# A change to a kernel

A Trainium2 kernel in Tile for eight cores. Each change is traced through the code before it is run; then its result is given, and at the end why.

## The inputs

From the reference program:

~~~python
D_MODEL = 1024
BATCH = 1
SEQ = 512
DEPTH = 1
GRID_W = 64
NA_HEADS = 8
NA_HEAD_DIM = 64
NA_WIDTH = NA_HEADS * NA_HEAD_DIM
NA_WIN_ROWS = 8
NA_WIN_COLS = 16
DIFF_HEADS = 4
DIFF_HEAD_DIM = 64
DIFF_V_DIM = 2 * DIFF_HEAD_DIM
DIFF_QK = DIFF_HEADS * 2 * DIFF_HEAD_DIM
DIFF_WIDTH = DIFF_HEADS * DIFF_V_DIM
MIX_WIDTH = NA_WIDTH + DIFF_WIDTH
IN_WIDTH = 3 * NA_WIDTH + 2 * DIFF_QK + DIFF_WIDTH
IN_SPLITS = (NA_WIDTH, 2 * NA_WIDTH, 3 * NA_WIDTH, 3 * NA_WIDTH + DIFF_QK, 3 * NA_WIDTH + 2 * DIFF_QK)
ATTN_BLOCK = 128
T5_BUCKETS = 32
T5_MAX_DIST = 128
PEER_HEADS = 8
PEER_NKEYS = 128
PEER_N = PEER_NKEYS * PEER_NKEYS
PEER_DKEY = 256
PEER_TOPK = 16
PEER_CHUNK = 128
LN_EPS = 1e-5
DN_ALPHA = (2.0 * DEPTH) ** 0.25
DN_BETA = (8.0 * DEPTH) ** -0.25
NEG_BIG = -1e30
kernel_name = "hybrid_natten_diffattn_peer_encoder"
_drawn_inputs = setup_float32
def setup_float32(seed: int = 0) -> dict:
    key = jax.random.key(0)
    ks = jax.random.split(key, 24)
    nrm = jax.random.normal
    f32 = jnp.float32
    d = D_MODEL
    return {
        "x": nrm(ks[0], (BATCH, SEQ, d), f32),
        "c": nrm(ks[1], (BATCH, d), f32),
        "w_ada": nrm(ks[2], (DEPTH, d, 6 * d), f32) * (0.2 * d ** -0.5),
        "b_ada": nrm(ks[3], (DEPTH, 6 * d), f32) * 0.01,
        "w_in": nrm(ks[4], (DEPTH, d, IN_WIDTH), f32) * d ** -0.5,
        "w_out": nrm(ks[5], (DEPTH, MIX_WIDTH, d), f32) * (MIX_WIDTH ** -0.5 * DN_BETA),
        "na_rpb": nrm(ks[6], (DEPTH, NA_HEADS, 2 * NA_WIN_ROWS - 1, 2 * NA_WIN_COLS - 1), f32) * 0.1,
        "t5_bias": nrm(ks[7], (T5_BUCKETS, DIFF_HEADS), f32) * 0.1,
        "lambda_q1": nrm(ks[8], (DEPTH, DIFF_HEAD_DIM), f32) * 0.1,
        "lambda_k1": nrm(ks[9], (DEPTH, DIFF_HEAD_DIM), f32) * 0.1,
        "lambda_q2": nrm(ks[10], (DEPTH, DIFF_HEAD_DIM), f32) * 0.1,
        "lambda_k2": nrm(ks[11], (DEPTH, DIFF_HEAD_DIM), f32) * 0.1,
        "diff_subln": 1.0 + 0.02 * nrm(ks[12], (DEPTH, DIFF_V_DIM), f32),
        "ln1_g": 1.0 + 0.02 * nrm(ks[13], (DEPTH, d), f32),
        "ln1_b": 0.02 * nrm(ks[14], (DEPTH, d), f32),
        "w_query": nrm(ks[15], (DEPTH, d, PEER_HEADS * PEER_DKEY), f32) * d ** -0.5,
        "sub_keys": nrm(ks[16], (DEPTH, 2, PEER_NKEYS, PEER_DKEY // 2), f32) * (PEER_DKEY // 2) ** -0.5,
        "expert_down": nrm(ks[17], (DEPTH, PEER_N, d), f32) * d ** -0.5,
        "expert_up": nrm(ks[18], (DEPTH, PEER_N, d), f32) * DN_BETA,
        "ln2_g": 1.0 + 0.02 * nrm(ks[19], (DEPTH, d), f32),
        "ln2_b": 0.02 * nrm(ks[20], (DEPTH, d), f32),
    }
def setup_float32(seed=0):
    import zlib
    import numpy as np
    out = dict(_drawn_inputs(seed))
    spreads = {}
    factors = {'na_rpb': 2.71,
     'lambda_k1': 4.971,
     'lambda_q2': 5.427,
     'diff_subln': 2.797,
     'ln2_g': 2.835,
     'ln2_b': 2.949}
    for name, (base, spread) in spreads.items():
        noise = np.random.default_rng([zlib.crc32(name.encode()), seed]).standard_normal(out[name].shape)
        drawn = base * np.exp(spread * noise) if base else spread * noise
        out[name] = __import__('jax').numpy.asarray(drawn.astype(out[name].dtype))
    for name, factor in factors.items():
        out[name] = (out[name] * factor).astype(out[name].dtype)
    return out
def setup_inputs():
    return {k: jnp.asarray(v).astype(jnp.bfloat16) for k, v in setup_float32(0).items()}
~~~

## The kernel

This version passes the check below.

~~~python
import math
import numpy as np
import ml_dtypes
from concourse import mybir
import concourse.bass as bass
BF = mybir.dt.bfloat16
F32 = mybir.dt.float32
I32 = mybir.dt.int32
AF = mybir.ActivationFunctionType
ALU = mybir.AluOpType
AX = mybir.AxisListType
GROUPS = [list(range(8))]
DN_ALPHA = 2.0 ** 0.25
LAMBDA_INIT = 0.8 - 0.6 * math.exp(0.0)
LN_EPS = 1e-5
NEG = -1e30
CAND = [(0, 1, 16), (1, 1, 8), (2, 2, 5), (4, 4, 3), (8, 8, 1)]
NCAND = sum(n * w for _, n, w in CAND)
def input_shard_spec():
    sh = ("core_a", "core_b", "hbm")
    return {
        "c": (None, sh),
        "w_ada": (None, sh, None),
        "expert_down": (None, sh, None),
        "expert_up": (None, sh, None),
    }
def _t5_onehot():
    rel = np.arange(1024) - 511
    n = np.abs(rel)
    large = 8 + sum((n >= b).astype(int) for b in (12, 16, 23, 32, 46, 64, 91))
    bucket = np.where(rel > 0, 16, 0) + np.where(n < 8, n, large)
    return (np.arange(32)[:, None] == bucket[None, :]).astype(ml_dtypes.bfloat16)
def _const_bf():
    ident = np.eye(128)
    c = np.arange(64)
    start = np.clip(c - 8, 0, 48)
    valid = (c[None, :] >= start[:, None]) & (c[None, :] < start[:, None] + 16)
    mask = np.where(valid, 0.0, NEG)
    mask = np.concatenate([mask[::-1], mask[::-1]], 0)
    z = np.zeros((128, 240))
    z[np.arange(128), 112 + np.arange(128) % 16] = 1.0
    i16 = np.broadcast_to(np.repeat(np.arange(16.0), 64), (128, 1024))
    return (np.concatenate([ident, ident[::-1], mask, z], 1).astype(ml_dtypes.bfloat16), i16.astype(ml_dtypes.bfloat16))
def _const_i32():
    p = np.arange(128)
    comb = 0.5 * ((p[:, None] % 64) == (p[None, :] % 64))
    comb16 = 0.125 * ((p[:, None] % 16) == (p[None, :] % 16))
    f = np.concatenate([np.eye(128), comb, comb16], 1).astype(np.float32).view(np.int32)
    rev = np.broadcast_to(127 - np.arange(128), (128, 128))
    code = []
    for a0, n, w in CAND:
        for a in range(a0, a0 + n):
            for b in range(w):
                code.append(255 - (16 * a + b))
    code = np.broadcast_to(np.array(code), (128, NCAND))
    return np.concatenate([f, rev, code], 1).astype(np.int32)
def kernel(tc, ins, outs):
    nc = tc.nc
    V, S, G, T = nc.vector, nc.scalar, nc.gpsimd, nc.tensor
    ET = mybir.EngineType
    cb, c16 = _const_bf()
    d_bf = nc.inline_tensor(cb, name="k_cbf")
    d_i16 = nc.inline_tensor(c16, name="k_i16")
    d_i32 = nc.inline_tensor(_const_i32(), name="k_ci32")
    d_t5 = nc.inline_tensor(_t5_onehot(), name="k_t5")
    tab = np.zeros((8, 2), np.float32)
    for r in range(8):
        tab[r] = (1.0, 0.0) if r % 2 == 0 else (0.0, -1.0)
    d_tab = nc.inline_tensor(tab, name="k_tab")
    s_rpb = nc.dram_tensor("s_rpb", [16, 128], BF, kind="Internal")
    s_t5 = nc.dram_tensor("s_t5", [1, 1024], BF, kind="Internal")
    s_x1 = nc.dram_tensor("s_x1", [64, 1024], F32, kind="Internal")
    s_mod = nc.dram_tensor("s_mod", [48, 128], F32, kind="Internal")
    def after(later, earlier):
        tc.add_manual_dep(later.ins if hasattr(later, "ins") else later,
                          (earlier.ins if hasattr(earlier, "ins") else earlier).name,
                          mybir.DependencyInfo(mybir.DependencyClass.Sync, mybir.DependencyReason.DATA),
                          reason="order of the loads")
    with tc.sbuf_pool(name="big", bufs=1) as BIG, tc.sbuf_pool(name="sm", bufs=1) as P, \
            tc.psum_pool(name="ps", bufs=1) as PS, tc.manual_schedule(engines={ET.SP, ET.DVE, ET.Pool, ET.PE, ET.Activation}):
        KB = 1024
        def psA(dtype=F32, shape=(128, 512)):
            return PS.tile(list(shape), dtype, name="psA", tag="A", bufs=6)
        def psB(dtype=F32, shape=(128, 512)):
            return PS.tile(list(shape), dtype, name="psB", tag="B", bufs=2)
        def at(kb, shape, dtype, name):
            return BIG.tile(shape, dtype, name=name, offset=int(kb * KB))
        x_sb = at(0, [128, 4, 1024], BF, "x_sb")
        xn = at(8, [128, 4, 1024], BF, "xn")
        hT = at(16, [128, 8, 512], BF, "hT")
        wa_a = at(24, [128, 2048], BF, "wa_a")
        wa_b = at(28, [128, 4096], BF, "wa_b")
        win = at(36, [128, 8, 448], BF, "win")
        wout = at(68, [128, 8, 1024], BF, "wout")
        wq = at(84, [128, 8, 2048], BF, "wq")
        dnT = at(116, [128, 8, 2048], BF, "dnT")
        every = at(148, [128, 8, 8, 64], BF, "every")
        up = at(0, [128, 16, 1024], BF, "up")
        act = at(40, [128, 16, 512], BF, "act")
        Gr = [at(kb, [128, 8, 256], BF, f"Gr{q}") for q, kb in enumerate((56, 60, 72, 76))]
        iota = at(32, [128, 128, 16], BF, "iota")
        oA = [at(84 + 4 * q, [128, 128, 16], BF, f"oA{q}") for q in range(4)]
        oB = [at(100 + 4 * q, [128, 128, 16], BF, f"oB{q}") for q in range(4)]
        Gs = [at(156 + 4 * q, [128, 8, 16, 16], BF, f"Gs{q}") for q in range(4)]
        modga = at(112, [128, 8, 16], F32, "modga")
        modgb = at(113, [128, 8, 32], F32, "modgb")
        recvN = at(170, [64, 8, 64], BF, "recvN")
        recvD = at(166, [64, 8, 128], F32, "recvD")
        cbf = P.tile([128, 560], BF, name="cbf")
        NCI = 512 + NCAND
        ci = P.tile([128, NCI], I32, name="ci")
        onehot = at(64, [32, 1024], BF, "onehot")
        c_sb = P.tile([128, 1], BF, name="c_sb")
        pad = P.tile([16, 128], BF, name="pad")
        t5c = P.tile([32, 1], BF, name="t5c")
        half_t = P.tile([128, 8], F32, name="half_t")
        ident, flip, mask = cbf[:, 0:128], cbf[:, 128:256], cbf[:, 256:320]
        zsel = cbf[:, 320:560]
        i16 = at(36, [128, 16, 64], BF, "i16")
        identf = ci[:, 0:128].bitcast(F32)
        comb = ci[:, 128:256].bitcast(F32)
        comb16 = ci[:, 256:384].bitcast(F32)
        rev, code = ci[:, 384:512], ci[:, 512:]
        for n in range(4):
            nc.sync.dma_start(out=x_sb[:, n, :], in_=ins["x"][0].rearrange("(n p) d -> p n d", p=128)[:, n, :])
        nc.scalar.dma_start(out=c_sb[:], in_=ins["c"][:, :].rearrange("o p -> p o"))
        nc.scalar.dma_start(out=onehot[:], in_=d_t5[:, :])
        nc.sync.dma_start(out=wa_a[:], in_=ins["w_ada"][0][:, 0:2048])
        b48 = P.tile([48, 128], BF, name="b48")
        nc.scalar.dma_start(out=b48[:], in_=ins["b_ada"][0].rearrange("(r c) -> r c", c=128))
        pid = nc.partition_id()
        head = pid // 2
        G.memset(pad[:], 0.0)
        nc.gpsimd.dma_start(out=t5c[:], in_=ins["t5_bias"][:, bass.ds(head, 1)])
        nc.gpsimd.dma_start(out=pad[0:15, 48:79], in_=ins["na_rpb"][0].rearrange("h r c -> r h c")[:, bass.ds(pid, 1), :])
        G.memset(half_t[:], -0.5)
        nc.gpsimd.dma_start(out=s_rpb[:, :], in_=pad[:])
        nc.sync.dma_start(out=cbf[:], in_=d_bf[:, :])
        wv = ins["w_in"][0].rearrange("(k p) e -> p k e", p=128)
        win_dma = []
        def load_win(j, base):
            win_dma.append(nc.sync.dma_start(out=win[:, :, 64 * j:64 * j + 64],
                                             in_=wv[:, :, bass.ds(pid * 64 + base, 64)]))
        load_win(1, 1536)
        load_win(3, 2048)
        load_win(0, 0)
        load_win(2, 512)
        for h in range(2):
            win_dma.append(nc.sync.dma_start(out=wa_b[:, 2048 * h:2048 * h + 2048],
                                             in_=ins["w_ada"][0][:, 2048 + 2048 * h:4096 + 2048 * h]))
        load_win(4, 1024)
        win_dma.append(nc.sync.dma_start(out=win[:, :, 320:448], in_=wv[:, :, bass.ds(head * 128 + 2560, 128)]))
        with tc.collective(replica_groups=GROUPS, shared_outs=[modga[:], modgb[:], recvN[:], recvD[:], every[:]], sems=5) as cc:
            mv = P.tile([128, 4, 2], F32, name="mv")
            st = P.tile([128, 4, 2, 6], F32, name="st")
            rstd = P.tile([128, 4], F32, name="rstd")
            def xstats(n):
                for h in range(2):
                    V.bn_stats(st[:, n, h, :], x_sb[:, n, 512 * h:512 * h + 512])
                V.bn_aggr(mv[:, n, :], st[:, n].rearrange("p a b -> p (a b)"))
            xstats(0)
            ex = P.tile([128, 1], F32, name="ex")
            S.activation(ex[:], c_sb[:], AF.Exp, scale=-1.0)
            V.tensor_scalar_add(ex[:], ex[:], 1.0)
            V.reciprocal(ex[:], ex[:])
            V.tensor_mul(ex[:], ex[:], c_sb[:])
            sc = P.tile([128, 2], BF, name="sc")
            V.tensor_copy(sc[:, 0:1], ex[:])
            V.tensor_sub(sc[:, 1:2], ex[:], sc[:, 0:1])
            xstats(1)
            t5r = at(66, [1, 1024], BF, "t5r")
            for h in range(2):
                pp = psA(shape=(1, 512))
                T.matmul(pp[:], t5c[:], onehot[:, 512 * h:512 * h + 512], start=True, stop=True)
                S.copy(t5r[:, 512 * h:512 * h + 512], pp[:])
            nc.scalar.dma_start(out=s_t5[:, :], in_=t5r[:])
            warm = psB()
            def keep_warm(n):
                for _ in range(n):
                    T.matmul(warm[:], x_sb[:, 0, 0:128], x_sb[:, 0, 0:512], start=True, stop=True)
            def gemv(w, n, name):
                mps = psA(shape=(128, n, 2))
                for j in range(n):
                    T.matmul(mps[:, j, :], w[:, 128 * j:128 * j + 128], sc[:], start=(j == 0), stop=(j == n - 1))
                modl = P.tile([128, n], F32, name=name)
                return modl, V.reduce_sum(modl[:], mps[:], axis=AX.X)
            keep_warm(4)
            nb = P.tile([128, 2], F32, name="nb")
            xstats(2)
            V.tensor_scalar_add(rstd[:, 0:2], mv[:, 0:2, 1], LN_EPS)
            G.tensor_tensor(rstd[:, 0:2], rstd[:, 0:2], half_t[:, 0:2], ALU.pow)
            modl_a, _ = gemv(wa_a, 16, "modl_a")
            xstats(3)
            hold = V.tensor_scalar_add(rstd[:, 2:4], mv[:, 2:4, 1], LN_EPS)
            G.tensor_tensor(rstd[:, 2:4], rstd[:, 2:4], half_t[:, 2:4], ALU.pow)
            V.scalar_tensor_tensor(nb[:], mv[:, 0:2, 0], -1.0, rstd[:, 0:2], ALU.mult, ALU.mult)
            for d in win_dma[4:]:
                after(d, hold)
            inc = cc.remote_dma_broadcast_einops(modga[:], modl_a[:], remote_sem=cc.sems[0], repeat="R p f -> S p R f")
            cc.wait_inc(cc.sems[0], inc, acquire=[modga[:]])
            for n in range(2):
                S.activation(xn[:, n, :], x_sb[:, n, :], AF.Identity, scale=rstd[:, n:n + 1], bias=nb[:, n:n + 1])
            for n in range(2, 4):
                V.tensor_scalar(xn[:, n, :], x_sb[:, n, :], mv[:, n, 0:1], rstd[:, n:n + 1], ALU.subtract, ALU.mult)
            mod = P.tile([128, 48], F32, name="mod")
            modp1 = P.tile([128, 48], F32, name="modp1")
            bT = P.tile([128, 48], F32, name="bT")
            pb = psA(BF, (128, 48))
            T.transpose(pb[:], b48[:], ident[0:48, 0:48])
            S.copy(bT[:], pb[:])
            keep_warm(7)
            pts = [psA(BF, (128, 2, 512)) for _ in range(4)]
            for n in (0, 2, 3, 1):
                for dt in range(8):
                    T.transpose(pts[dt // 2][:, dt % 2, 128 * n:128 * n + 128], xn[:, n, 128 * dt:128 * dt + 128], ident)
            V.reduce_sum(mod[:, 0:16], modga[:].rearrange("p r f -> p f r"), axis=AX.X)
            V.tensor_tensor(mod[:, 0:16], mod[:, 0:16], bT[:, 0:16], ALU.add)
            V.tensor_scalar_add(modp1[:, 0:16], mod[:, 0:16], 1.0)
            for dt in range(8):
                pt = pts[dt // 2][:, dt % 2, :]
                if dt not in (2, 3):
                    V.tensor_scalar(hT[:, dt, :], pt, modp1[:, 8 + dt:9 + dt], mod[:, dt:dt + 1], ALU.mult, ALU.add)
                else:
                    S.activation(hT[:, dt, :], pt, AF.Identity, scale=modp1[:, 8 + dt:9 + dt], bias=mod[:, dt:dt + 1])
            TZ = P.tile([128, 896], BF, name="TZ")
            nc.gpsimd.dma_start(out=TZ[:], in_=bass.AP(s_t5, 0, [[1, 128], [1, 896]]))
            BB = P.tile([128, 14, 64], BF, name="BB")
            for h in range(2):
                nc.gpsimd.dma_start(out=BB[64 * h:64 * h + 64], in_=bass.AP(s_rpb, h * 128, [[1, 64], [128, 14], [1, 64]]))
            lams = P.tile([128, 4, 64], BF, name="lams")
            for j, nm in enumerate(("lambda_q1", "lambda_k1", "lambda_q2", "lambda_k2")):
                nc.gpsimd.dma_start(out=lams[:, j, :], in_=ins[nm][0:1, :].broadcast_to([128, 64]))
            tabs = P.tile([128, 2], F32, name="tabs")
            nc.gpsimd.dma_start(out=tabs[:], in_=d_tab[bass.ds(pid, 1), :].broadcast_to([128, 2]))
            sub = P.tile([64, 128], BF, name="sub")
            nc.gpsimd.dma_start(out=sub[:], in_=ins["diff_subln"][0:1, :].broadcast_to([64, 128]))
            subf = P.tile([64, 128], F32, name="subf")
            G.tensor_scalar_mul(subf[:], sub[:], 1.0 - LAMBDA_INIT)
            BBf = BB[:].rearrange("p u c -> p (u c)")
            def bias(m, qt):
                if m == 0:
                    o = 64 * (6 - 2 * qt)
                    return BBf[:, o:o + 512]
                return TZ[:, 128 * (3 - qt):128 * (3 - qt) + 512]
            ednv = ins["expert_down"][0].rearrange("(i p) d -> p i d", p=128)
            wov = ins["w_out"][0].rearrange("(k p) e -> p k e", p=128)
            wqv = ins["w_query"][0].rearrange("(k p) e -> p k e", p=128)
            bulk = list(win_dma)
            def load(out, in_, depth=2):
                i = nc.sync.dma_start(out=out, in_=in_)
                after(i, bulk[-depth])
                bulk.append(i)
            dnr = {}
            def load_dn(g):
                dnr[g] = at((44, 48, 52, 56, 60, 0, 4, 8)[g], [128, 2, 1024], BF, f"dnr{g}")
                load(dnr[g][:], ednv[:, 2 * g:2 * g + 2, :])
            keys = P.tile([128, 2, 128], BF, name="keys")
            rows = {}
            load_dn(0)
            nc.sync.dma_start(out=ci[:], in_=d_i32[:, :])
            for g in range(1, 4):
                load_dn(g)
            for nm in ("ln1_g", "ln1_b"):
                rows[nm] = P.tile([128, 512], BF, name="row_" + nm)
                for hf in range(2):
                    nc.sync.dma_start(out=rows[nm][64 * hf:64 * hf + 64, :],
                                      in_=ins[nm][0:1, 512 * hf:512 * hf + 512].broadcast_to([64, 512]))
            xo = P.tile([128, 512], BF, name="xo")
            xv = ins["x"][0].rearrange("(q r a) d -> r q a d", q=4, r=8)
            for hf in range(2):
                nc.sync.dma_start(out=xo[64 * hf:64 * hf + 64, :], in_=xv[bass.ds(pid, 1), :, :, 512 * hf:512 * hf + 512])
            for h in range(4):
                load(wout[:, 2 * h:2 * h + 2, :], wov[:, 2 * h:2 * h + 2, :])
            load_dn(4)
            load_dn(5)
            for c0 in (0, 1024):
                for h in range(8):
                    load(wq[:, h, c0:c0 + 1024], wqv[:, h, c0:c0 + 1024], depth=3 if c0 == 0 and h < 2 else 4)
                    if c0 == 0 and h == 1:
                        load_dn(6)
                    if c0 == 0 and h == 3:
                        load_dn(7)
                if c0 == 0:
                    nc.sync.dma_start(out=keys[:], in_=ins["sub_keys"][0].rearrange("p n k -> n p k"))
            qk = at(156, [128, 2, 512], BF, "qk")
            vN = P.tile([128, 4, 64], BF, name="vN")
            vD = P.tile([128, 4, 128], BF, name="vD")
            for j in range(2):
                pp = psA()
                for dt in range(8):
                    T.matmul(pp[:], win[:, dt, 128 * j:128 * j + 128], hT[:, dt, :], start=(dt == 0), stop=(dt == 7))
                if j == 0:
                    S.activation(qk[:, j, :], pp[:], AF.Copy, scale=0.125)
                else:
                    V.tensor_copy(qk[:, j, :], pp[:])
            nm = P.tile([128, 8], F32, name="nm")
            rs_ = P.tile([128, 8], F32, name="rs_")
            rl = P.tile([128, 8], F32, name="rl")
            oN = at(171, [128, 4, 64], BF, "oN")
            oD = at(160, [128, 4, 128], F32, "oD")
            tiles = [(1, qt) for qt in range(4)] + [(0, qt) for qt in range(4)]
            pst, ptt = {}, {}
            def att_s(t):
                m, qt = tiles[t]
                sl = slice(64 * m, 64 * m + 64)
                pp = psA()
                T.matmul(pp[:], qk[sl, 0, 128 * qt:128 * qt + 128], qk[sl, 1, :], start=True, stop=False)
                T.matmul(pp[:], flip, bias(m, qt), start=False, stop=True)
                V.reduce_max(nm[:, t:t + 1], pp[:], axis=AX.X, negate=True)
                pst[t] = at(64 + t % 2, [128, 512], BF, f"pS{t}")
                S.activation(pst[t][:], pp[:], AF.Exp, bias=nm[:, t:t + 1], accum_out=rs_[:, t:t + 1])
            def att_t(t):
                pt = psA(BF, (128, 4, 128))
                for kt in range(4):
                    T.transpose(pt[:, kt, :], pst[t][:, 128 * kt:128 * kt + 128], ident)
                ptt[t] = at(66 + t % 2, [128, 4, 128], BF, f"pT{t}")
                V.tensor_copy(ptt[t][:], pt[:])
                V.reciprocal(rl[:, t:t + 1], rs_[:, t:t + 1])
                if tiles[t][0]:
                    V.tensor_scalar_mul(rl[:, t:t + 1], rl[:, t:t + 1], fac[:])
            def att_o(t):
                m, qt = tiles[t]
                w = 128 if m else 64
                v = vD if m else vN
                po = psA(shape=(128, w))
                for kt in range(4):
                    T.matmul(po[:], ptt[t][:, kt, :], v[:, kt, :], start=(kt == 0), stop=(kt == 3))
                S.activation((oD if m else oN)[:, qt, :], po[:], AF.Copy, scale=rl[:, t:t + 1])
            def vproj(n):
                pp = psA(shape=(128, 192))
                for dt in range(8):
                    T.matmul(pp[:], hT[:, dt, 128 * n:128 * n + 128], win[:, dt, 256:448], start=(dt == 0), stop=(dt == 7))
                V.tensor_copy(vN[:, n, :], pp[:, 0:64])
                S.copy(vD[:, n, :], pp[:, 64:192])
            def row_gates():
                pm = psB(shape=(48, 128))
                T.matmul(pm[:], modp1[:], identf, start=True, stop=True)
                mrow = P.tile([48, 128], F32, name="mrow")
                S.copy(mrow[:], pm[:])
                nc.gpsimd.dma_start(out=s_mod[:, :], in_=mrow[:])
            def load_gate_a():
                for hf in range(2):
                    nc.gpsimd.dma_start(out=gate_a[64 * hf:64 * hf + 64, :],
                                        in_=bass.AP(s_mod, 2 * 1024 + 512 * hf, [[0, 64], [1, 512]]))
            def load_gate_f():
                nc.gpsimd.dma_start(out=gate_f[:], in_=bass.AP(s_mod, 5 * 1024, [[128, 8], [0, 16], [1, 128]]))
            gate_a = P.tile([128, 512], F32, name="gate_a")
            gate_f = P.tile([128, 128], F32, name="gate_f")
            def down_t(i, dve=False, ps=psB):
                t = dnr[i // 2]
                pt = ps(BF, (128, 8, 128))
                for dt in range(8):
                    T.transpose(pt[:, dt, :], t[:, i % 2, 128 * dt:128 * dt + 128], ident)
                (V.tensor_copy if dve else S.copy)(dnT[:, :, 128 * i:128 * i + 128], pt[:])
            lp = P.tile([128, 2, 64], F32, name="lp")
            ls = P.tile([128, 2], F32, name="ls")
            le = P.tile([128, 2], F32, name="le")
            lam = P.tile([128, 1], F32, name="lam")
            def lam_a():
                V.tensor_tensor(lp[:, 0, :], lams[:, 0, :], lams[:, 1, :], ALU.mult)
                V.tensor_tensor(lp[:, 1, :], lams[:, 2, :], lams[:, 3, :], ALU.mult)
                V.reduce_sum(ls[:], lp[:], axis=AX.X)
                S.activation(le[:], ls[:], AF.Exp)
            def lam_b():
                V.tensor_sub(lam[:], le[:, 0:1], le[:, 1:2])
                V.tensor_scalar_add(lam[:], lam[:], LAMBDA_INIT)
                V.scalar_tensor_tensor(fac[:], lam[:], tabs[:, 1:2], tabs[:, 0:1], ALU.mult, ALU.add)
            fac = P.tile([128, 1], F32, name="fac")
            od = at(156, [64, 4, 128], F32, "od")
            sq = at(158, [64, 4, 128], F32, "sq")
            ms = P.tile([64, 4], F32, name="ms")
            odn = P.tile([64, 4, 128], BF, name="odn")
            rd = recvD[:].rearrange("p (h m) e -> p h m e", m=2)
            def mod_b():
                modl_b, _ = gemv(wa_b, 32, "modl_b")
                inc = cc.remote_dma_broadcast_einops(modgb[:], modl_b[:], remote_sem=cc.sems[4], repeat="R p f -> S p R f")
                cc.wait_inc(cc.sems[4], inc, acquire=[modgb[:]])
            def mod_c():
                V.reduce_sum(mod[:, 16:48], modgb[:].rearrange("p r f -> p f r"), axis=AX.X)
                V.tensor_tensor(mod[:, 16:48], mod[:, 16:48], bT[:, 16:48], ALU.add)
                V.tensor_scalar_add(modp1[:, 16:48], mod[:, 16:48], 1.0)
            ods = at(162, [64, 4, 128], F32, "ods")
            mod_b()
            for t in range(11):
                if t < 8:
                    att_s(t)
                if t == 0:
                    lam_a()
                if t in (1, 2):
                    vproj(2 * t - 2)
                    vproj(2 * t - 1)
                if t == 2:
                    lam_b()
                    V.tensor_tensor(BB[:], BB[:], mask.unsqueeze(1).broadcast_to([128, 14, 64]), ALU.add)
                if 2 <= t <= 9:
                    att_t(t - 2)
                if t >= 3:
                    att_o(t - 3)
                if t == 6:
                    inc2 = cc.remote_dma_broadcast_einops(recvD[:], oD[:], remote_sem=cc.sems[2],
                                                          rearrange="R (S a) q e -> S (q a) R e", strict_dest=True, sizes={"a": 16})
                    cc.wait_inc(cc.sems[2], inc2, acquire=[recvD[:]])
                    load_gate_a()
                if t == 4:
                    mod_c()
                if t == 5:
                    row_gates()
                if t == 9:
                    V.tensor_tensor(od[:], rd[:, :, 0, :], rd[:, :, 1, :], ALU.add)
                    V.tensor_tensor(sq[:], od[:], od[:], ALU.mult)
                    G.tensor_tensor(ods[:], od[:], subf[:].unsqueeze(1).broadcast_to([64, 4, 128]), ALU.mult)
                    V.reduce_sum(ms[:], sq[:], axis=AX.X)
                    V.tensor_scalar(ms[:], ms[:], 1.0 / 128, LN_EPS, ALU.mult, ALU.add)
                if 3 <= t <= 8:
                    down_t(t - 3, t % 2 == 0)
                if t == 10:
                    inc1 = cc.remote_dma_broadcast_einops(recvN[:], oN[:], remote_sem=cc.sems[1],
                                                          rearrange="R (S a) q e -> S (q a) R e", strict_dest=True, sizes={"a": 16})
                    cc.wait_inc(cc.sems[1], inc1, acquire=[recvN[:]])
            G.tensor_tensor(ms[:], ms[:], half_t[0:64, 0:4], ALU.pow)
            V.tensor_tensor(odn[:], ods[:], ms[:].unsqueeze(2).broadcast_to([64, 4, 128]), ALU.mult)
            G.iota(iota[:], pattern=[[1, 128], [0, 16]], base=0, channel_multiplier=0, allow_small_or_imprecise_dtypes=True)
            load_gate_f()
            for i in range(6, 11):
                down_t(i, False, psB if i < 9 else psA)
            mixT = P.tile([128, 8, 64], BF, name="mixT")
            rNf = recvN[:].rearrange("p r e -> p (r e)")
            for j0 in (4, 0):
                pt = psA(BF, (128, 4, 64))
                for j in range(j0, j0 + 4):
                    src = rNf[:, 128 * j:128 * j + 128] if j < 4 else odn[:, j - 4, :]
                    T.transpose(pt[:, j - j0, :], src, ident[0:64, 0:64])
                V.tensor_copy(mixT[:, j0:j0 + 4, :], pt[:])
            py = psA()
            for dt in (4, 5, 6, 7, 0, 1, 2, 3):
                for hf in range(2):
                    T.matmul(py[64 * hf:64 * hf + 64, :], mixT[:, dt, :], wout[:, dt, 512 * hf:512 * hf + 512],
                             start=(dt == 4), stop=(dt == 3))
            epsr = P.tile([1, 130], F32, name="epsr")
            G.memset(epsr[:, 0:1], 0.0)
            G.memset(epsr[:, 1:2], LN_EPS)
            G.memset(epsr[:, 2:130], 1.0)
            def ln_stats(y, tg, cmat, first, fill=None):
                st_ = P.tile([128, 6], F32, name="st" + tg)
                mv_ = P.tile([128, 2], F32, name="mv" + tg)
                pc = psA(shape=(128, 2))
                T.matmul(pc[:], epsr[:, 2:130], epsr[:, 0:2], start=True, stop=False)
                V.bn_stats(st_[:], y)
                V.bn_aggr(mv_[:], st_[:])
                V.scalar_tensor_tensor(mv_[:, 1:2], mv_[:, 0:1], mv_[:, 0:1], mv_[:, 1:2], ALU.mult, ALU.add)
                if fill is not None:
                    fill()
                T.matmul(pc[:], cmat, mv_[:], start=False, stop=True)
                cm = P.tile([128, 2], F32, name="cm" + tg)
                V.tensor_copy(cm[:], pc[:])
                rs = P.tile([128, 1], F32, name="rs" + tg)
                V.scalar_tensor_tensor(rs[:], cm[:, 0:1], cm[:, 0:1], cm[:, 1:2], ALU.mult, ALU.subtract, reverse1=True)
                G.tensor_tensor(rs[:], rs[:], half_t[:, 0:1], ALU.pow)
                first(cm)
                return cm, rs
            y1 = at(162, [128, 512], F32, "y1")
            V.tensor_tensor(y1[:], py[:], gate_a[:], ALU.mult)
            V.scalar_tensor_tensor(y1[:], xo[:], DN_ALPHA, y1[:], ALU.mult, ALU.add)
            def dummies(n):
                pw = psB()
                for _ in range(n):
                    T.matmul(pw[:], wout[:, 0, 0:128], wout[:, 0, 0:512], start=True, stop=True)
            def fill1():
                down_t(11)
                down_t(12)
                dummies(2)
            def fill2():
                down_t(13)
                down_t(14)
                dummies(4)
            cm, rs = ln_stats(y1[:], "1", comb, lambda cm: V.scalar_tensor_tensor(
                y1[:], y1[:], cm[:, 0:1], rows["ln1_g"][:], ALU.subtract, ALU.mult), fill1)
            x1 = P.tile([128, 512], F32, name="x1")
            V.scalar_tensor_tensor(x1[:], y1[:], rs[:], rows["ln1_b"][:], ALU.mult, ALU.add)
            cm, rs = ln_stats(x1[:], "2", comb, lambda cm: None, fill2)
            xn1 = at(164, [128, 512], F32, "xn1")
            V.tensor_scalar(xn1[:], x1[:], cm[:, 0:1], rs[:], ALU.subtract, ALU.mult)
            keysT = P.tile([128, 2, 128], BF, name="keysT")
            pk = psB(BF, (128, 2, 128))
            for p_ in range(2):
                T.transpose(pk[:, p_, :], keys[:, p_, :], ident)
            S.copy(keysT[:], pk[:])
            down_t(15)
            dummies(1)
            pth = [psA(shape=(128, 2, 128)) for _ in range(2)]
            for b in (0, 2, 1, 3):
                T.transpose(pth[b // 2][:, b % 2, :], xn1[:, 128 * b:128 * b + 128], identf)
            h32 = at(160, [128, 8, 64], F32, "h32")
            hhi = P.tile([128, 8, 64], BF, name="hhi")
            hlo = P.tile([128, 8, 64], BF, name="hlo")
            for out in (hhi, h32):
                for dt in (0, 2, 4, 6, 1, 3, 5, 7):
                    src = pth[dt % 4 // 2][:, dt % 2, 64 * (dt // 4):64 * (dt // 4) + 64]
                    if dt % 4 < 2:
                        V.tensor_scalar(out[:, dt, :], src, modp1[:, 32 + dt:33 + dt], mod[:, 24 + dt:25 + dt], ALU.mult, ALU.add)
                    else:
                        S.activation(out[:, dt, :], src, AF.Identity, scale=modp1[:, 32 + dt:33 + dt], bias=mod[:, 24 + dt:25 + dt])
                if out is hhi:
                    inc3 = cc.remote_dma_broadcast_einops(every[:], hhi[:], remote_sem=cc.sems[3], repeat="R p d t -> S p R d t")
                    cc.wait_inc(cc.sems[3], inc3, acquire=[every[:]])
            V.tensor_sub(hlo[:], h32[:], hhi[:])
        eupv = ins["expert_up"][0].rearrange("(i p) d -> p i d", p=128)
        up_dma = []
        for g in range(8):
            i = nc.sync.dma_start(out=up[:, 2 * g:2 * g + 2, :], in_=eupv[:, 2 * g:2 * g + 2, :])
            after(i, bulk[-2])
            bulk.append(i)
            up_dma.append(i)
            if g == 1:
                nc.sync.dma_start(out=i16[:], in_=d_i16[:, :])
        x1r = P.tile([128, 4, 128], F32, name="x1r")
        for hf in range(2):
            nc.sync.dma_start(out=s_x1[:, 512 * hf:512 * hf + 512], in_=x1[64 * hf:64 * hf + 64, :])
        for q in range(4):
            nc.sync.dma_start(out=x1r[:, q, :], in_=bass.AP(s_x1, 16 * 1024 * q, [[128, 8], [1024, 16], [1, 128]]))
        for nm_ in ("ln2_g", "ln2_b"):
            rows[nm_] = P.tile([128, 128], BF, name="row_" + nm_)
            nc.sync.dma_start(out=rows[nm_][:], in_=bass.AP(ins[nm_].tensor if hasattr(ins[nm_], "tensor") else ins[nm_], 0, [[128, 8], [0, 16], [1, 128]]))
        recvP = [at(116 + 2 * q, [128, 1024], BF, f"recvP{q}") for q in range(4)]
        fin = [at(124 + 2 * q, [128, 1024], BF, f"fin{q}") for q in range(4)]
        with tc.collective(replica_groups=GROUPS, shared_outs=[g[:] for g in Gr], sems=4) as cc2:
            def down(i, mid=None):
                pp = psA()
                for dt in range(8):
                    if dt == 4 and mid is not None:
                        mid()
                    T.matmul(pp[:], dnT[:, dt, 128 * i:128 * i + 128], every[:, :, dt, :], start=(dt == 0), stop=(dt == 7))
                S.activation(act[:, i, :].rearrange("p (q r a) -> p r q a", q=4, r=8), pp[:].rearrange("p (r q a) -> p r q a", r=8, q=4),
                             AF.Gelu)
            qhi = at(80, [128, 16, 64], BF, "qhi")
            qlo = at(82, [128, 16, 64], BF, "qlo")
            sp = at(64, [128, 8, 128], I32, "sp")
            spf = sp[:].bitcast(F32)
            tops = P.tile([128, 8, 16], F32, name="tops")
            pqs = {}
            def query(g, part):
                if part == 0:
                    pqs[g] = psB(shape=(128, 8, 64))
                pq = pqs[g]
                for h8 in range(8):
                    hp = 8 * g + h8
                    for dt in range(8):
                        mi = T.matmul(pq[:, h8, :], wq[:, dt, 128 * hp:128 * hp + 128], (hhi, hlo)[part][:, dt, :],
                                      start=(part == 0 and h8 == 0 and dt == 0), stop=(part == 1 and h8 == 7 and dt == 7))
                if g == 0 and part == 0:
                    after(up_dma[0], mi)
                if part == 1:
                    S.copy(qhi[:, 8 * g:8 * g + 8, :], pq[:])
                    V.tensor_tensor(qlo[:, 8 * g:8 * g + 8, :], pq[:], qhi[:, 8 * g:8 * g + 8, :], ALU.subtract)
            def scores(g):
                pS = psA(shape=(128, 4, 128))
                for hq2 in range(2):
                    for p_ in range(2):
                        for par in range(2):
                            hp = ((2 * g + hq2) * 2 + par) * 2 + p_
                            o = pS[64 * par:64 * par + 64, hq2 * 2 + p_, :]
                            T.matmul(o, qhi[:, hp, :], keysT[:, p_, :], start=True, stop=False)
                            T.matmul(o, qlo[:, hp, :], keysT[:, p_, :], start=False, stop=True)
                V.scalar_tensor_tensor(sp[:, 4 * g:4 * g + 4, :], pS[:].bitcast(I32), -128,
                                       rev.unsqueeze(1).broadcast_to([128, 4, 128]),
                                       ALU.bitwise_and, ALU.bitwise_or)
            def top16(g):
                for j in range(4 * g, 4 * g + 4):
                    V.max(tops[:, j, 0:8], spf[:, j, :])
                    V.match_replace(spf[:, j, :], tops[:, j, 0:8], spf[:, j, :], -3.0e38)
                    V.max(tops[:, j, 8:16], spf[:, j, :])
            query(0, 0)
            query(0, 1)
            query(1, 0)
            scores(0)
            top16(0)
            query(1, 1)
            down(0)
            scores(1)
            top16(1)
            down(1)
            down(2)
            topi = tops[:].bitcast(I32)
            idi = P.tile([128, 8, 16], I32, name="idi")
            V.tensor_scalar(idi[:], topi, 127, 127, ALU.bitwise_and, ALU.bitwise_xor)
            idf = P.tile([128, 4, 2, 16], BF, name="idf")
            V.tensor_copy(idf[:], idi[:].rearrange("p (h q) k -> p h q k", q=2))
            tv = tops[:].rearrange("p (h q) k -> p h q k", q=2)
            cand = P.tile([128, 4, NCAND], F32, name="cand")
            pos = 0
            for a0, n, w in CAND:
                o = cand[:, :, pos:pos + n * w].rearrange("p h (a b) -> p h a b", a=n)
                V.tensor_tensor(o, tv[:, :, 0, a0:a0 + n].unsqueeze(3).broadcast_to([128, 4, n, w]),
                                tv[:, :, 1, 0:w].unsqueeze(2).broadcast_to([128, 4, n, w]), ALU.add)
                pos += n * w
            cci = cand[:].bitcast(I32)
            V.scalar_tensor_tensor(cci, cci, -256, code.unsqueeze(1).broadcast_to([128, 4, NCAND]),
                                   ALU.bitwise_and, ALU.bitwise_or)
            best = P.tile([128, 4, 16], F32, name="best")
            for j in range(4):
                V.max(best[:, j, 0:8], cand[:, j, :])
                V.match_replace(cand[:, j, :], best[:, j, 0:8], cand[:, j, :], -3.0e38)
                V.max(best[:, j, 8:16], cand[:, j, :])
            cdi = P.tile([128, 2, 64], I32, name="cdi")
            bi = best[:].bitcast(I32).rearrange("p h k -> p (h k)")
            V.tensor_scalar(cdi[:, 0, :], bi, 255, 255, ALU.bitwise_and, ALU.bitwise_xor)
            V.tensor_scalar(cdi[:, 1, :], cdi[:, 0, :], 15, None, ALU.bitwise_and)
            V.tensor_scalar(cdi[:, 0, :], cdi[:, 0, :], 4, None, ALU.logical_shift_right)
            cdf = P.tile([128, 2, 64], BF, name="cdf")
            V.tensor_copy(cdf[:], cdi[:])
            ge = P.tile([128, 4, 16], F32, name="ge")
            V.tensor_tensor(ge[:], best[:], best[:, :, 0:1].broadcast_to([128, 4, 16]), ALU.subtract)
            ijg = P.tile([128, 3, 64], BF, name="ijg")
            eqs = [at(68 + 2 * s_, [128, 16, 64], BF, f"eq{s_}") for s_ in range(2)]
            with nc.allow_low_precision(reason="integers up to 127 with one non-zero term per sum"):
                for s_ in range(2):
                    V.tensor_tensor(eqs[s_][:], cdf[:, s_, :].unsqueeze(1).broadcast_to([128, 16, 64]), i16[:], ALU.is_equal)
                    ev = eqs[s_][:].rearrange("p a (h k) -> p h a k", h=4)
                    (V if s_ else G).tensor_tensor(ev, ev, idf[:, :, s_, :].unsqueeze(3).broadcast_to([128, 4, 16, 16]), ALU.mult)
                for s_ in (1, 0):
                    e = eqs[s_]
                    for w in (8, 4, 2):
                        V.tensor_tensor(e[:, 0:w], e[:, 0:w], e[:, w:2 * w], ALU.add)
                    V.tensor_tensor(ijg[:, s_, :], e[:, 0], e[:, 1], ALU.add)
                down(3)
                down(4)
                down(5)
                S.activation(ge[:], ge[:], AF.Exp)
                gs = P.tile([128, 4], F32, name="gs")
                V.reduce_sum(gs[:], ge[:], axis=AX.X)
                V.reciprocal(gs[:], gs[:])
                V.tensor_tensor(ijg[:, 2, :].rearrange("p (h k) -> p h k", h=4), ge[:],
                                gs[:].unsqueeze(2).broadcast_to([128, 4, 16]), ALU.mult)
            ent = P.tile([128, 3, 64], BF, name="ent")
            def entries():
                pe_ = psA(shape=(128, 3, 64))
                for par in range(2):
                    sl = slice(64 * par, 64 * par + 64)
                    for s_ in range(3):
                        T.matmul(pe_[sl, s_, :], ijg[sl, s_, :], ident[sl, sl], start=True, stop=True)
                V.tensor_copy(ent[:], pe_[:])
            def onehots(q):
                def eb(s_):
                    return ent[:, s_, 16 * q:16 * q + 16].unsqueeze(1).broadcast_to([128, 128, 16])
                V.tensor_tensor(oB[q][:], iota[:], eb(1), ALU.is_equal)
                V.tensor_tensor(oA[q][:], iota[:], eb(0), ALU.is_equal)
                V.tensor_tensor(oA[q][:], oA[q][:], eb(2), ALU.mult)
            def gates(g4):
                q, t4 = g4 // 4, g4 % 4
                pg = psB(shape=(128, 4, 128))
                for t in range(4):
                    T.matmul(pg[:, t, :], oB[q][:, :, 4 * t4 + t], oA[q][:, :, 4 * t4 + t], start=True, stop=True)
                S.copy(Gs[q][:].rearrange("p s i t -> p t (s i)")[:, 4 * t4:4 * t4 + 4, :], pg[:])
                if t4 == 3:
                    inc = cc2.remote_dma_broadcast_einops(Gr[q][:], Gs[q][:].rearrange("p s i t -> p s (i t)"),
                                                          remote_sem=cc2.sems[q], rearrange="R p S f -> S p R f")
                    cc2.wait_inc(cc2.sems[q], inc, acquire=[Gr[q][:]])
            nxt = 0
            for i in range(6, 16):
                mid = None
                if i in (12, 14):
                    mid = lambda: gates(nxt)
                down(i, mid)
                nxt += mid is not None
                if i == 7:
                    entries()
                    for q in range(4):
                        onehots(q)
                if i >= 9:
                    for _ in range(2):
                        gates(nxt)
                        nxt += 1
        with tc.collective(replica_groups=GROUPS, shared_outs=[t[:] for t in recvP + fin], sems=9) as cc:
            actv = act[:].rearrange("p i (q r a) -> p i q r a", q=4, r=8)
            part, fst, outd = {}, {}, {}
            def weigh(q):
                grv = Gr[q][:].rearrange("p r (i a) -> p i r a", i=16)
                for i in range(0, 16, 4):
                    a = actv[:, i:i + 4, q]
                    V.tensor_tensor(a, a, grv[:, i:i + 4], ALU.mult)
            def upp(q, hooks):
                cols = [(0, 512), (512, 1024)] if q < 3 else [(0, 512), (512, 768), (768, 1024)]
                pu = [psA(shape=(128, b - a)) for a, b in cols]
                if q < 3:
                    steps = [(i, hf) for i in range(16) for hf in range(2)]
                else:
                    steps = [(i, hf) for hf in range(3) for i in range(16)]
                for n, (i, hf) in enumerate(steps):
                    T.matmul(pu[hf][:], act[:, i, 128 * q:128 * q + 128], up[:, i, cols[hf][0]:cols[hf][1]], start=(i == 0), stop=(i == 15))
                    if n in hooks:
                        hooks[n]()
                part[q] = at(132 + 2 * q, [128, 1024], BF, f"part{q}")
                if q < 3:
                    V.tensor_copy(part[q][:, 0:512], pu[0][:])
                    S.copy(part[q][:, 512:1024], pu[1][:])
                else:
                    S.copy(part[q][:, 0:512], pu[0][:])
                    V.tensor_copy(part[q][:, 512:768], pu[1][:])
                    inc = cc.remote_dma_broadcast_einops(recvP[q][:, 0:768], part[q][:, 0:768], remote_sem=cc.sems[8],
                                                         rearrange="R (S a) c -> S (R a) c", sizes={"a": 16})
                    cc.wait_inc(cc.sems[8], inc, acquire=[recvP[q][:, 0:768]])
                    V.tensor_copy(part[q][:, 768:1024], pu[2][:])
                    inc = cc.remote_dma_broadcast_einops(recvP[q][:, 768:1024], part[q][:, 768:1024], remote_sem=cc.sems[q],
                                                         rearrange="R (S a) c -> S (R a) c", sizes={"a": 16})
                    cc.wait_inc(cc.sems[q], inc, acquire=[recvP[q][:, 768:1024]])
                    return
                inc = cc.remote_dma_broadcast_einops(recvP[q][:], part[q][:], remote_sem=cc.sems[q],
                                                     rearrange="R (S a) c -> S (R a) c", sizes={"a": 16})
                cc.wait_inc(cc.sems[q], inc, acquire=[recvP[q][:]])
            def final_a(q):
                pf = psB(shape=(128, 128))
                for g in range(8):
                    T.matmul(pf[:], zsel[:, 112 - 16 * g:240 - 16 * g], recvP[q][:, 128 * g:128 * g + 128],
                             start=(g == 0), stop=(g == 7))
                y2 = P.tile([128, 128], F32, name="y2", bufs=2)
                yi = V.tensor_tensor(y2[:], pf[:], gate_f[:], ALU.mult)
                if q == 3:
                    after(outd[2], yi)
                V.scalar_tensor_tensor(y2[:], x1r[:, q, :], DN_ALPHA, y2[:], ALU.mult, ALU.add)
                fst[q] = y2
            def final_b(q):
                y2 = fst[q]
                cm, rs = ln_stats(y2[:], f"f{q}", comb16, lambda cm: V.scalar_tensor_tensor(
                    y2[:], y2[:], cm[:, 0:1], rows["ln2_g"][:], ALU.subtract, ALU.mult))
                of = P.tile([128, 128], BF, name="of", bufs=2)
                V.scalar_tensor_tensor(of[:], y2[:], rs[:], rows["ln2_b"][:], ALU.mult, ALU.add)
                inc = cc.remote_dma_broadcast_einops(fin[q][:].rearrange("p (g c) -> p g c", g=8), of[:], remote_sem=cc.sems[4 + q],
                                                     repeat="R (g a) c -> S (R a) g c", sizes={"a": 16})
                cc.wait_inc(cc.sems[4 + q], inc, acquire=[fin[q][:]])
                outd[q] = nc.sync.dma_start(out=outs[0][0][128 * q:128 * q + 128, :], in_=fin[q][:])
            weigh(0)
            for q in range(4):
                hooks = {}
                if q > 0:
                    hooks = {11: (lambda q=q: final_a(q - 1)), 22: (lambda q=q: final_b(q - 1))}
                if q < 3:
                    hooks[7] = lambda q=q: weigh(q + 1)
                upp(q, hooks)
            final_a(3)
            final_b(3)
~~~

## The check

Each version is built for the chip and then run in the instruction-level simulator with its race detector on. The run must end, and the outputs must be finite and agree with the reference within bounds. A version can fail by a data race, a semaphore race, a deadlock, NaN or inf, wrong values, a read of memory that it has not written, or a refusal by the build. The simulator fills memory that was never written with NaN and refuses most reads of bytes that still belong to an earlier tile. Tile gives a tile its slot at its first write; tiles of one tag take their slots in the order in which the code first writes them, while other ready work may be reordered; a deadlock over slots is found when the kernel is built.

## Change 1, to the kernel above

~~~diff
--- before.py
+++ after.py
@@ -216,9 +216,10 @@
             V.reduce_sum(mod[:, 0:16], modga[:].rearrange("p r f -> p f r"), axis=AX.X)
             V.tensor_tensor(mod[:, 0:16], mod[:, 0:16], bT[:, 0:16], ALU.add)
             V.tensor_scalar_add(modp1[:, 0:16], mod[:, 0:16], 1.0)
-            for dt in range(8):
+            ORDER = (0, 4, 1, 5, 2, 6, 3, 7)
+            for dt in ORDER:
                 pt = pts[dt // 2][:, dt % 2, :]
-                if dt not in (2, 3):
+                if dt not in (4, 5, 6):
                     V.tensor_scalar(hT[:, dt, :], pt, modp1[:, 8 + dt:9 + dt], mod[:, dt:dt + 1], ALU.mult, ALU.add)
                 else:
                     S.activation(hT[:, dt, :], pt, AF.Identity, scale=modp1[:, 8 + dt:9 + dt], bias=mod[:, dt:dt + 1])
@@ -257,7 +258,7 @@
             keys = P.tile([128, 2, 128], BF, name="keys")
             rows = {}
             load_dn(0)
-            nc.sync.dma_start(out=ci[:], in_=d_i32[:, :])
+            nc.sync.dma_start(out=ci[:, 0:384], in_=d_i32[:, 0:384])
             for g in range(1, 4):
                 load_dn(g)
             for nm in ("ln1_g", "ln1_b"):
@@ -282,17 +283,16 @@
                         load_dn(7)
                 if c0 == 0:
                     nc.sync.dma_start(out=keys[:], in_=ins["sub_keys"][0].rearrange("p n k -> n p k"))
+            nc.sync.dma_start(out=ci[:, 384:NCI], in_=d_i32[:, 384:NCI])
             qk = at(156, [128, 2, 512], BF, "qk")
             vN = P.tile([128, 4, 64], BF, name="vN")
             vD = P.tile([128, 4, 128], BF, name="vD")
-            for j in range(2):
-                pp = psA()
-                for dt in range(8):
-                    T.matmul(pp[:], win[:, dt, 128 * j:128 * j + 128], hT[:, dt, :], start=(dt == 0), stop=(dt == 7))
-                if j == 0:
-                    S.activation(qk[:, j, :], pp[:], AF.Copy, scale=0.125)
-                else:
-                    V.tensor_copy(qk[:, j, :], pp[:])
+            pqk = [psA(), psA()]
+            for dt in ORDER:
+                for j in range(2):
+                    T.matmul(pqk[j][:], win[:, dt, 128 * j:128 * j + 128], hT[:, dt, :], start=(dt == 0), stop=(dt == 7))
+            S.activation(qk[:, 0, :], pqk[0][:], AF.Copy, scale=0.125)
+            V.tensor_copy(qk[:, 1, :], pqk[1][:])
             nm = P.tile([128, 8], F32, name="nm")
             rs_ = P.tile([128, 8], F32, name="rs_")
             rl = P.tile([128, 8], F32, name="rl")
@@ -411,8 +411,8 @@
                     G.tensor_tensor(ods[:], od[:], subf[:].unsqueeze(1).broadcast_to([64, 4, 128]), ALU.mult)
                     V.reduce_sum(ms[:], sq[:], axis=AX.X)
                     V.tensor_scalar(ms[:], ms[:], 1.0 / 128, LN_EPS, ALU.mult, ALU.add)
-                if 3 <= t <= 8:
-                    down_t(t - 3, t % 2 == 0)
+                if t in (4, 6, 8):
+                    down_t(t // 2 - 2)
                 if t == 10:
                     inc1 = cc.remote_dma_broadcast_einops(recvN[:], oN[:], remote_sem=cc.sems[1],
                                                           rearrange="R (S a) q e -> S (q a) R e", strict_dest=True, sizes={"a": 16})
@@ -421,8 +421,8 @@
             V.tensor_tensor(odn[:], ods[:], ms[:].unsqueeze(2).broadcast_to([64, 4, 128]), ALU.mult)
             G.iota(iota[:], pattern=[[1, 128], [0, 16]], base=0, channel_multiplier=0, allow_small_or_imprecise_dtypes=True)
             load_gate_f()
-            for i in range(6, 11):
-                down_t(i, False, psB if i < 9 else psA)
+            for i in range(3, 8):
+                down_t(i, False, psB if i < 6 else psA)
             mixT = P.tile([128, 8, 64], BF, name="mixT")
             rNf = recvN[:].rearrange("p r e -> p (r e)")
             for j0 in (4, 0):
@@ -466,13 +466,12 @@
                 for _ in range(n):
                     T.matmul(pw[:], wout[:, 0, 0:128], wout[:, 0, 0:512], start=True, stop=True)
             def fill1():
-                down_t(11)
-                down_t(12)
-                dummies(2)
+                down_t(8)
+                down_t(9)
+                down_t(10)
             def fill2():
-                down_t(13)
-                down_t(14)
-                dummies(4)
+                for i in range(11, 15):
+                    down_t(i)
             cm, rs = ln_stats(y1[:], "1", comb, lambda cm: V.scalar_tensor_tensor(
                 y1[:], y1[:], cm[:, 0:1], rows["ln1_g"][:], ALU.subtract, ALU.mult), fill1)
             x1 = P.tile([128, 512], F32, name="x1")
@@ -486,7 +485,7 @@
                 T.transpose(pk[:, p_, :], keys[:, p_, :], ident)
             S.copy(keysT[:], pk[:])
             down_t(15)
-            dummies(1)
+            dummies(3)
             pth = [psA(shape=(128, 2, 128)) for _ in range(2)]
             for b in (0, 2, 1, 3):
                 T.transpose(pth[b // 2][:, b % 2, :], xn1[:, 128 * b:128 * b + 128], identf)
~~~

### Trace

1. The hunks in order.
 - hT loop: order becomes `ORDER = (0, 4, 1, 5, 2, 6, 3, 7)`. ScalarE takes dt 4, 5, 6 instead of 2, 3. Touches the four `pts` banks (tag A), `hT`, `mod`, `modp1`.
 - `ci` load: first DMA narrowed to columns 0:384.
 - Second `ci` DMA for 384:NCI, on the sync queue after the `wq` loads.
 - QK projection: two tag-A tiles `pqk` held together, dt outer in `ORDER`, j inner, then both evacuations.
 - Loop over t: `down_t` only at t = 4, 6, 8, always copied by ScalarE (tag B).
 - After the loop: `range(3, 8)`, tag B for i < 6, else tag A.
 - `fill1`, `fill2`: `down_t` 8..10 and 11..14, no dummies. Later `dummies(1)` becomes `dummies(3)`.

2. hT loop, coverage and banks. `ORDER` has each of 0..7 once, so all eight slices of `hT` are written. VectorE receives 0, 1, 2, 3, 7 and ScalarE receives 4, 5, 6. `pts[dt // 2]` puts 0,1 in the first tile, 2,3 in the second, 4,5 in the third, 6,7 in the fourth; each tile is 128 x 2 x 512 bf16, which is 2 KiB, one bank. Could the two engines meet in one bank? Only the fourth is shared: ScalarE reads dt 6, VectorE reads dt 7. The Trainium skill's PSUM page calls even two reads of one bank and quadrant by two engines a collision, so an order is needed. dt 6 precedes dt 7 in the code, and Tile's bank tracking serializes a same-bank pair of two engines within a tensor. VectorE therefore waits for ScalarE at dt 7. No loop of waits results: ScalarE needs only `mod`, `modp1` and the transposes, all earlier. Both forms compute `pt * modp1 + mod`, with [128, 1] fp32 scalars and bf16 output in SBUF, legal on either engine.

3. QK accumulation. First trip: dt = 0, j = 0 and j = 1, both `start=(dt == 0)`. Second trip: dt = 4, neither start nor stop. A middle trip, dt = 2, likewise. Last trip: dt = 7, both `stop=(dt == 7)`. Starting and ending entries of `ORDER` are 0 and 7, so the flags fall on the first and last matmul of each group. Would interleaving let one start clear the other's bits? A start clears one bank in the quadrants written (PSUM page); `pqk[0]` and `pqk[1]` are [128, 512] fp32, one full bank each, and two live tiles never share a bank. The sums are the same eight terms in another order, in fp32. The stationary `win[:, dt, 128 * j:128 * j + 128]` covers columns 0..255, written by `load_win` 0 to 3.

4. Slots of tag A (6 slots). Before `pqk`, the four `pts` tiles are live and the preceding tile is `pb`, consumed by `S.copy(bT[:], pb[:])`; before that, `mps`, consumed by the `reduce_sum` of `gemv`. So `pqk[0]` and `pqk[1]` can occupy the two slots besides `pts`, whose users have no dependence on the projection. First writes come j = 0 then j = 1, the order of creation. The next tag-A tile is `mps` of `mod_b`, then `att_s(0)`; these need slots of `pts` tiles, freed by the hT loop already issued. PE waits for `hT[:, 4, :]` from ScalarE on its second trip, and ScalarE's work there does not wait on PE's projection. The question of a cycle closes: ScalarE reaches `S.activation(qk[:, 0, :], pqk[0][:]...)` only after dt 4, 5, 6 are done.

5. `ci` bytes. NCAND = 16 + 8 + 10 + 12 + 8 = 54, so NCI = 566; `_const_i32` has 384 + 128 + 54 = 566 columns. 0:384 and 384:566 cover it exactly. `identf`, `comb`, `comb16` live in 0:384; `rev, code = ci[:, 384:512], ci[:, 512:]` in the second part. First reader of the late part: `scores(0)` through `rev`, in the second collective, after the late DMA in code, so the read is tracked. First reader of the early part: `row_gates` at t = 5.

6. Could the late DMA hang the sync queue, or could a reader wait on it in a ring? It stands behind the `wq` loads. `wq` spans 84 to 116 KiB and overlies `modga` (112) and `modgb` (113), so its first write waits for `mod_c` at t = 4, on VectorE. If `row_gates` were tied conservatively to the whole `ci`, it would wait for the SP queue, which waits for `mod_c`. `mod_c` is at t = 4 and needs `modgb` and `bT`, not `ci`. `row_gates` comes at t = 5, so the chain runs one way. `load_dn(6)` and `load_dn(7)` in that queue wait on `x_sb` and `xn`, whose last reads are before the projection. No ring.

7. `down_t` indices. Loop: t = 4 gives 4 // 2 - 2 = 0, t = 6 gives 1, t = 8 gives 2. Then 3..7, then 8, 9, 10 in `fill1`, 11..14 in `fill2`, then 15. All 16 slices of `dnT` are written once, before `down(0)` reads them. With `dve` False everywhere, ScalarE reads a bf16 PSUM tile and writes SBUF, which is legal.

8. Lifetimes of `dnr`, now read later. Tiles sit at 44, 48, 52, 56, 60, 0, 4, 8 KiB, 4 KiB each. Overlying tiles: `act` 40..56, `Gr[0]` and `Gr[1]` at 56..64, `up` 0..32. `act` is first written by `down(0)`, `up` by the loads after the first collective, `Gr` by remote writes in the second. All `down_t` calls precede the end of the first collective in code, and `dnr[7]` was read last by `down_t(15)` both before and after the change. Does anything ahead of them on a queue need their release? `iota` at 32..36 overlies `wa_b` only (28..36), and `win` ends at 43 KiB, below `dnr[0]`. No SP load before the `up` loads reuses a `dnr` range, so no early waiter exists.

9. Tag B, 2 slots. In the loop: `down_t(0)` at t = 4, `row_gates` at t = 5, `down_t(1)`, `down_t(2)`. Afterwards 3, 4, 5 in tag B and 6, 7 in tag A: again three and two tiles. `fill2` creates four tag-B tiles in a row; the third needs ScalarE's copy of the first. ScalarE has nothing queued there that waits on a later PE instruction: its entries are the copies themselves, then `keysT`. PE thus moves on.

10. The fills run while `pc` is open: `T.matmul(pc[:], epsr..., start=True, stop=False)` before, `cmat` with `start=False` after. Do the transposes disturb its bits? They clear the bits of their own bank, and they are in tag B, while `pc` is tag A and still live. `pc` keeps its bits. The fills take no tag-A slot, so `py` and `pc` are not squeezed.

11. Removed dummies only wrote the unread `pw`; no value hung on them. `dummies(3)` reads `wout`, which is loaded and still in place: `eqs`, `Gr[2]`, `Gr[3]`, `qhi`, `qlo` over it belong to the next collective, and the call stands where `dummies(1)` stood. Remote transfers and `wait_inc` lines are untouched, so semaphore counts are unchanged. The extra DMA gets its own completion tracking from Tile.

12. Weighing. The riskiest new access is the fourth `pts` bank, read by ScalarE at dt 6 and VectorE at dt 7; same-bank serialization within the tile closes it. Next are the reordered start/stop flags, closed by 0 first and 7 last, and the late `ci` load, closed by 566 columns and a one-way wait chain. No fault was found; the forecast is that the version passes.

Verdict before the run: it passes the check (chance of passing: 91 in 100).

### Result

The version passed the check.

## Why change 1 passed

A near version read memory that it had not written, or went out of bounds:

~~~text
concourse.bass_interp.WorkerFailure: Worker process crashed during simulation: 1 (exit code 1), 7 (exit code 1)
Worker 1 raised RuntimeError: Attempt to read data for sbuf tensor ci_139 (id: 40) accessed memory that's uninitialized
(The other workers' errors are in this exception's `raised`, and on stderr.)
~~~

From that version to this one:

~~~diff
--- before.py
+++ after.py
@@ -259,4 +259,5 @@
             rows = {}
             load_dn(0)
+            nc.sync.dma_start(out=ci[:, 0:384], in_=d_i32[:, 0:384])
             for g in range(1, 4):
                 load_dn(g)
@@ -283,4 +284,5 @@
                 if c0 == 0:
                     nc.sync.dma_start(out=keys[:], in_=ins["sub_keys"][0].rearrange("p n k -> n p k"))
+            nc.sync.dma_start(out=ci[:, 384:NCI], in_=d_i32[:, 384:NCI])
             qk = at(156, [128, 2, 512], BF, "qk")
             vN = P.tile([128, 4, 64], BF, name="vN")
@@ -502,5 +504,4 @@
                     cc.wait_inc(cc.sems[3], inc3, acquire=[every[:]])
             V.tensor_sub(hlo[:], h32[:], hhi[:])
-        nc.sync.dma_start(out=ci[:], in_=d_i32[:, :])
         eupv = ins["expert_up"][0].rearrange("(i p) d -> p i d", p=128)
         up_dma = []
~~~

The place where the near version broke is `ci`, whose single load this change splits in two.

`row_gates()` at t == 5 runs `T.matmul(pm[:], modp1[:], identf, ...)`. `identf` is `ci[:, 0:128]`; `comb` in both `ln_stats` calls of the first collective is `ci[:, 128:256]`. In this version `nc.sync.dma_start(out=ci[:, 0:384], in_=d_i32[:, 0:384])` stands before all of these, so Tile orders each read behind that write. The other 182 columns (NCI = 566) hold `rev` and `code`. Their first reader is `scores(0)` in `cc2`, and `ci[:, 384:NCI]` is loaded long before it. The two slices leave no column out.

The near version had neither load. It had only `nc.sync.dma_start(out=ci[:], in_=d_i32[:, :])` after the first collective's block, which stands after `row_gates` and both layer norms. A dependency tracker can order a read only behind a write that the code places earlier; that later load merely follows the reads. The message names `ci_139` as uninitialized on worker 1; worker 7 crashed too, but its error is not printed here. It names no instruction; the first reader in code order is the `identf` matmul, so that is the likely one.

The deciding rule, that a read needs an earlier write of its bytes, comes from the check and the message.

The trace in hindsight. Step 5 decided it: it counts 384 + 128 + 54 = 566 columns, names `row_gates` as first reader of the early part and `scores(0)` of the late one, and finds the late load ahead of its reader; the early load stands ahead of `row_gates` in the code. Step 6 shows the late load adds no ring of waits. The final weighing put the shared fourth `pts` bank first and `ci` third, while the near version broke at `ci`. Step 2 rests on Tile serializing same-bank accesses of two engines. The pass does bear out the slot order of steps 4 and 9, since a deadlock over slots would have been found at the build. The chip was not run.

To carry over. When one load of a constant tile is split or moved, list the column range behind each alias of that tile and confirm that a write of that range stands earlier in the code than the alias's first reader.
